# A change to a kernel

A Trainium2 kernel in raw Bass for eight cores. Each change is traced through the code before it is run; then its result is given, and at the end why.

## The reference

~~~python
import jax, jax.numpy as jnp
from jax import lax
import numpy as np
D_MODEL = 1024
BATCH = 8
SEQ = 2048
DEPTH = 1
DEC_BATCH = 128
DEC_SEQ = 1
PAST_LEN = 16384
PAGE_SIZE = 128
D_MIX = D_MODEL
HEAD_DIM = 64
D_A = D_MIX // 2
D_B = D_MIX - D_A
N_GROUPS_A = D_A // HEAD_DIM
N_GROUPS_B = D_B // HEAD_DIM
K_A = 31
K_B = 3
D_FF = 2816
D_IN = 2 * D_A + 3 * D_B
LN_EPS = 1e-5
ALPHA = (2 * DEPTH) ** 0.25
BETA = (8 * DEPTH) ** -0.25
kernel_name = "hybrid_conformer_shortconv_decoder_step"
def layer_norm(x, g, b):
    xf = x.astype(jnp.float32)
    mu = jnp.mean(xf, axis=-1, keepdims=True)
    var = jnp.mean(jnp.square(xf - mu), axis=-1, keepdims=True)
    return ((xf - mu) * lax.rsqrt(var + LN_EPS)).astype(x.dtype) * g + b
def swiglu(x, w_gate, w_up, w_down):
    return (jax.nn.silu(x @ w_gate) * (x @ w_up)) @ w_down
def causal_depthwise(ctx, new, w):
    k = w.shape[0]
    full = jnp.concatenate([ctx, new], axis=1)
    out = lax.conv_general_dilated(
        full, w[:, None, :], window_strides=(1,), padding='VALID',
        dimension_numbers=('NWC', 'WIO', 'NWC'), feature_group_count=w.shape[1])
    return out, full[:, full.shape[1] - (k - 1):]
def token_mixers(h, ctx_a, ctx_b, w_in, b_in, w_dw_a, b_dw_a, ln_conv_g, ln_conv_b, w_dw_b, w_o, b_o):
    z = h @ w_in + b_in
    a_val, a_gate, g_b, g_c, b_val = jnp.split(
        z, [D_A, 2 * D_A, 2 * D_A + D_B, 2 * D_A + 2 * D_B], axis=-1)
    u = a_val * jax.nn.sigmoid(a_gate)
    ua, new_ctx_a = causal_depthwise(ctx_a, u, w_dw_a)
    ua = jax.nn.silu(layer_norm(ua + b_dw_a, ln_conv_g, ln_conv_b))
    v = g_c * b_val
    vb, new_ctx_b = causal_depthwise(ctx_b, v, w_dw_b)
    ub = g_b * vb
    out = jnp.concatenate([ua, ub], axis=-1) @ w_o + b_o
    return out, new_ctx_a, new_ctx_b
def trunk_layer(x, ctx_a, ctx_b, ln_f1_g, ln_f1_b, f1_wg, f1_wu, f1_wd,
                w_in, b_in, w_dw_a, b_dw_a, ln_conv_g, ln_conv_b, w_dw_b, w_o, b_o,
                ln_mix_g, ln_mix_b, f2_wg, f2_wu, f2_wd, ln_f2_g, ln_f2_b):
    x = layer_norm(ALPHA * x + 0.5 * swiglu(x, f1_wg, f1_wu, f1_wd), ln_f1_g, ln_f1_b)
    m, new_a, new_b = token_mixers(x, ctx_a, ctx_b, w_in, b_in, w_dw_a, b_dw_a,
                                   ln_conv_g, ln_conv_b, w_dw_b, w_o, b_o)
    x = layer_norm(ALPHA * x + m, ln_mix_g, ln_mix_b)
    x = layer_norm(ALPHA * x + 0.5 * swiglu(x, f2_wg, f2_wu, f2_wd), ln_f2_g, ln_f2_b)
    return x, new_a, new_b
def setup_inputs(seed: int = 0) -> dict:
    key = jax.random.key(seed)
    ks = iter(jax.random.split(key, 32))
    f32 = jnp.float32
    def nrm(shape, scale):
        return jax.random.normal(next(ks), shape, f32) * scale
    def gain(shape):
        return 1.0 + nrm(shape, 0.02)
    L = DEPTH
    return {
        "x_prompt": nrm((BATCH, SEQ, D_MODEL), 1.0),
        "x_sample": nrm((DEC_BATCH, DEC_SEQ, D_MODEL), 1.0),
        "state_conv_a": nrm((L, DEC_BATCH, K_A - 1, D_A), 0.5),
        "state_conv_b": nrm((L, DEC_BATCH, K_B - 1, D_B), 0.5),
        "ln_f1_g": gain((L, D_MODEL)),
        "ln_f1_b": nrm((L, D_MODEL), 0.02),
        "f1_wg": nrm((L, D_MODEL, D_FF), D_MODEL ** -0.5),
        "f1_wu": nrm((L, D_MODEL, D_FF), D_MODEL ** -0.5),
        "f1_wd": nrm((L, D_FF, D_MODEL), BETA * D_FF ** -0.5),
        "w_in": nrm((L, D_MODEL, D_IN), D_MODEL ** -0.5),
        "b_in": nrm((L, D_IN), 0.02),
        "w_dw_a": nrm((L, K_A, D_A), K_A ** -0.5),
        "b_dw_a": nrm((L, D_A), 0.02),
        "ln_conv_g": gain((L, D_A)),
        "ln_conv_b": nrm((L, D_A), 0.02),
        "w_dw_b": nrm((L, K_B, D_B), K_B ** -0.5),
        "w_o": nrm((L, D_MIX, D_MODEL), BETA * D_MIX ** -0.5),
        "b_o": nrm((L, D_MODEL), 0.02),
        "ln_mix_g": gain((L, D_MODEL)),
        "ln_mix_b": nrm((L, D_MODEL), 0.02),
        "f2_wg": nrm((L, D_MODEL, D_FF), D_MODEL ** -0.5),
        "f2_wu": nrm((L, D_MODEL, D_FF), D_MODEL ** -0.5),
        "f2_wd": nrm((L, D_FF, D_MODEL), BETA * D_FF ** -0.5),
        "ln_f2_g": gain((L, D_MODEL)),
        "ln_f2_b": nrm((L, D_MODEL), 0.02),
    }
def reference(x_prompt, x_sample, state_conv_a, state_conv_b,
              ln_f1_g, ln_f1_b, f1_wg, f1_wu, f1_wd,
              w_in, b_in, w_dw_a, b_dw_a, ln_conv_g, ln_conv_b, w_dw_b, w_o, b_o,
              ln_mix_g, ln_mix_b, f2_wg, f2_wu, f2_wd, ln_f2_g, ln_f2_b):
    yp, ys = x_prompt, x_sample
    pa_list, pb_list, sa_list, sb_list = [], [], [], []
    for l in range(DEPTH):
        params = (ln_f1_g[l], ln_f1_b[l], f1_wg[l], f1_wu[l], f1_wd[l],
                  w_in[l], b_in[l], w_dw_a[l], b_dw_a[l], ln_conv_g[l], ln_conv_b[l],
                  w_dw_b[l], w_o[l], b_o[l], ln_mix_g[l], ln_mix_b[l],
                  f2_wg[l], f2_wu[l], f2_wd[l], ln_f2_g[l], ln_f2_b[l])
        ctx_a0 = jnp.zeros((yp.shape[0], K_A - 1, D_A), yp.dtype)
        ctx_b0 = jnp.zeros((yp.shape[0], K_B - 1, D_B), yp.dtype)
        yp, pa, pb = trunk_layer(yp, ctx_a0, ctx_b0, *params)
        ys, sa, sb = trunk_layer(ys, state_conv_a[l], state_conv_b[l], *params)
        pa_list.append(pa); pb_list.append(pb); sa_list.append(sa); sb_list.append(sb)
    new_conv_a_prompt = jnp.stack(pa_list)
    new_conv_b_prompt = jnp.stack(pb_list)
    new_conv_a_sample = jnp.stack(sa_list)
    new_conv_b_sample = jnp.stack(sb_list)
    return (yp, ys, new_conv_a_prompt, new_conv_b_prompt, new_conv_a_sample, new_conv_b_sample)
~~~

## The kernel

This version passes the check below. Parts that the changes do not touch are left out, as marked.

~~~python
import contextlib
import numpy as np
import concourse.bass as bass
import concourse.mybir as mybir
from concourse.bass_utils import run_bass_kernel_spmd
F32 = mybir.dt.float32
BF16 = mybir.dt.bfloat16
AF = mybir.ActivationFunctionType
ALU = mybir.AluOpType
AX = mybir.AxisListType
D = 1024
FF = 2816
NFC = FF // 128
KC = D // 128
DA = 512
DIN = 2560
NIC = DIN // 128
SEQ = 2048
NS = 16
KA = 31
KB = 3
NCORE = 8
BLK = 1024
NTB = (BLK, BLK + NS)
ALPHA = float(2.0 ** 0.25)
EPS = 1e-5
NSLOT = 4
C_BIN = 0
C_WA = C_BIN + NIC
C_BA = C_WA + 4 * KA
C_LG = C_BA + 4
C_LB = C_LG + 4
C_WB = C_LB + 4
C_MK = C_WB + 4 * KB
C_BP = C_MK + 16
NCST = C_BP + 32
UW = 1056
class _Op:
    __slots__ = ("eng", "fn", "deps", "dma", "idx", "inc", "waits", "count")
class Prog:
    ENGS = ("pe", "act", "dve", "pool", "sp")
    def __init__(self, nc, stack):
        self.nc = nc
        self.stack = stack
        self.ops = []
        self.lastw = {}
        self.readers = {}
        self.dma_cnt = {}
        self.sems = {}
        self.eng_ops = {e: [] for e in self.ENGS}
        self.spot = {}
        self.near = {}
    def place(self, token, region, lo, size):
        self.spot[token] = (region, lo, lo + size)
    def meets(self, token):
        if token not in self.spot:
            return ()
        if token not in self.near:
            (r, lo, hi) = self.spot[token]
            self.near[token] = [o for o, (r2, lo2, hi2) in self.spot.items()
                                if r2 == r and lo2 < hi and lo < hi2 and o[0] != token[0]]
        return self.near[token]
    def sem(self, name):
        if name not in self.sems:
            self.sems[name] = self.stack.enter_context(self.nc.semaphore(name))
        return self.sems[name]
# ... lines 67 to 180 left out
WORDER = [4, 0, 5, 1, 6, 2, 7, 3, 12, 16, 13, 17, 8, 14, 18, 9, 15, 19, 10, 11]
NXS = 5
NXB = 2
def build_nc():
    nc = bass.Bass("TRN2", target_bir_lowering=False)
    dt = nc.dram_tensor
    def din(name, shape):
        return dt(name, list(shape), F32, kind="ExternalInput").ap()
    def dout(name, shape):
        return dt(name, list(shape), F32, kind="ExternalOutput").ap()
# ... lines 191 to 221 left out
    with stack:
        def sb(name, shape, dtype):
            return stack.enter_context(nc.sbuf_tensor("sb_" + name, list(shape), dtype))
        P = Prog(nc, stack)
# ... lines 226 to 248 left out
        RH = sb("RH", [128, NFC * NTB[1]], BF16)
        RW = sb("RW", [128, NFC * D], BF16)
        RHF = RH[:].bitcast(F32)
        RWF = RW[:].bitcast(F32)
# ... lines 253 to 260 left out
        Z = RHF[:, o:o + 4096].rearrange("p (q c) -> p q c", q=8)
# ... lines 262 to 287 left out
        UV = RWF[:, o // 4:o // 4 + 1028]
# ... lines 289 to 297 left out
        def small(name, n, parts):
            nonlocal o
            v = RWF[:, o // 4:o // 4 + n]
            for j in range(parts):
                P.place((name, j), "W", o + j * (4 * n // parts), 4 * n // parts)
            o += 4 * n
            return v
# ... lines 305 to 308 left out
        CB = small("CB", 128, 1).rearrange("p (c t) -> p c t", c=4)
# ... lines 310 to 313 left out
        ps = stack.enter_context(nc.psum_tensor("ps", [128, 8 * 512], F32))
        psb = ps[:].bitcast(BF16)
        def pst(b, n=1):
            return tuple(("ps", b + i) for i in range(n))
        def bank(b, n=1):
            return slice(b * 512, (b + n) * 512)
        def cc(col):
            return cst[:, col:col + 1]
# ... lines 322 to 328 left out
        def tiles_of(b):
            t = [(i, i * 128, 128) for i in range(8)]
            return t + [(8, BLK, NS)] if b == 1 else t
        def groups_of(b):
            return [(0, 512), (512, 512)] if b == 0 else [(0, 352), (352, 344), (696, NTB[1] - 696)]
        def over(b, tok0, n):
            return [t0 for (_, t0, nn) in tiles_of(b) if t0 < tok0 + n and t0 + nn > tok0]
        def groups_at(b, tok0, n):
            return [g0 for (g0, nn) in groups_of(b) if g0 < tok0 + n and g0 + nn > tok0]
        def xT_rhs(b, k, tok0, n):
            if b == 1:
                return xT1[:, k, tok0:tok0 + n]
            q = tok0 // 256
            return xT0[:, q, k, 0:n] if n <= 256 else xT0[:, q:q + n // 256, k, :]
        def xT_tile(b, tok0, n):
            if b == 1:
                return xT1[:, :, tok0:tok0 + n]
            return xT0[:, tok0 // 256, :, tok0 % 256:tok0 % 256 + n]
        def split_ps(tok0, n):
            if tok0 + n <= BLK:
                return [(tok0, n, 0)]
            m = BLK - tok0
            return [(tok0, m, 0), (BLK, n - m, m)]
# ... lines 352 to 360 left out
        def fetch_one():
            i = state["fetched"]
            if i >= len(stream):
                return
            state["fetched"] += 1
            s_ = i % NSLOT
            src, w_ = stream[i]
            P.op("pool", lambda e: e.dma_start(out=ring[:, s_, 0:w_], in_=src, max_dma_last_dim=8192),
                 writes=[("ring", s_)], dma="ring%d" % s_)
        def next_slot():
            i = state["used"]
            state["used"] += 1
            assert i < state["fetched"]
            return i % NSLOT
        def refill():
            while state["fetched"] < state["done"] + NSLOT and state["fetched"] < len(stream):
                fetch_one()
        def chunk_done(b, tok0):
            if tok0 == groups_of(b)[-1][0]:
                state["done"] += 1
        def new_xq():
            s_ = state["xq"] % NXS
            state["xq"] += 1
            return s_
        def rows(kind, b, tok0, n):
            if kind == "x":
                return xp[b * BLK + tok0: b * BLK + tok0 + n, :] if tok0 < BLK else xs_in
            return xkeep[kind][b][tok0:tok0 + n, :]
        def load_rows(kind, b, tile, after=()):
            (t, tok0, n) = tile
            s_ = new_xq()
            src = xkeep[0][b][t:BLK:8, :] if kind == 0 and t < 8 else rows(kind, b, tok0, n)
            rd = list(after)
            if kind != "x":
                rd += [("xk", kind, b, t_) for t_ in (range(8) if kind == 0 and t < 8 else [t])]
            P.op("sp", lambda e: e.dma_start(out=xq[:n, s_, :], in_=src), reads=rd, writes=[("xq", s_)], dma="xq%d" % s_)
            return s_
        def store_rows(dst, tok, s_, n, co=slice(0, D), nm=""):
            P.op("sp", lambda e: e.dma_start(out=dst, in_=xq[:n, s_, co]), reads=[("xq", s_)], writes=[tok],
                 dma="st%d%s" % (s_, nm))
        def load_ln(idx, slot, after=()):
            P.op("sp", lambda e: e.dma_start(out=lnb[:, slot, :], in_=lnbc[idx]), reads=list(after), writes=[("lnb", slot)],
                 dma="c_ln%d" % slot)
        def load_consts(after):
            P.op("sp", lambda e: e.dma_start(out=ident[:], in_=identd), reads=after, writes=["ident"], dma="c_ident")
            P.op("sp", lambda e: e.dma_start(out=cst[:], in_=cstd), writes=["cst"], dma="c_cst")
            P.op("pool", lambda e: e.dma_start(out=wv[:], in_=wvd), writes=["wv"], dma="c_wv")
        def use_consts():
            P.op("dve", lambda e: e.tensor_copy(out=ident_bf[:], in_=ident[:]), reads=["ident"], writes=["ident_bf"])
            for h in range(2):
                P.op("dve", lambda e, h=h: e.tensor_scalar(out=hbg[:, 4 * h:4 * h + 4],
                                                           in0=cst[:, C_BIN + 4 - 4 * h:C_BIN + 8 - 4 * h], scalar1=0.5,
                                                           scalar2=None, op0=ALU.mult), reads=["cst"], writes=["hbg"])
        def rstd_a(n, sl, eps, mv, tg):
            P.op("dve", lambda e: e.tensor_scalar(out=mv[:n, sl, 4:5], in0=mv[:n, sl, 1:2], scalar1=eps, scalar2=None,
                                                  op0=ALU.add), reads=[("mv" + tg, sl)], writes=[("mv1" + tg, sl)])
            P.op("pool", lambda e: e.tensor_tensor(out=mv[:n, sl, 2:3], in0=mv[:n, sl, 4:5], in1=neghalf[:n, 0:1], op=ALU.pow),
                 reads=[("mv1" + tg, sl), "neghalf"], writes=[("mv2" + tg, sl)])
        def rstd_b(n, sl, mv, tg):
            P.op("dve", lambda e: e.scalar_tensor_tensor(out=mv[:n, sl, 3:4], in0=mv[:n, sl, 0:1], scalar=-1.0,
                                                          in1=mv[:n, sl, 2:3], op0=ALU.mult, op1=ALU.mult),
                 reads=[("mv" + tg, sl), ("mv2" + tg, sl)], writes=[("mv3" + tg, sl)])
# ... lines 423 to 438 left out
        def bn_half(c, h):
            s_, n, sl = c["s"], c["n"], c["sl"]
            P.op("dve", lambda e: e.bn_stats(out=stt[:n, sl, h, :], in_=xq[:n, s_, h * 512:(h + 1) * 512]),
                 reads=[("xq", s_)], writes=[("stt", sl, h)])
# ... lines 443 to 454 left out
        def invert(c):
            n, sl = c["n"], c["sl"]
            P.op("dve", lambda e: e.reciprocal(out=mv[:n, sl, 2:3], in_=mv[:n, sl, 4:5]), reads=[("mv1", sl)],
                 writes=[("mv2", sl)])
        def ln_gain(c, h0=0, h1=2, slot=0):
            s_, n, sl = c["s"], c["n"], c["sl"]
            co = slice(h0 * 512, h1 * 512)
            P.op("dve", lambda e: e.scalar_tensor_tensor(out=xq[:n, s_, co], in0=xq[:n, s_, co], scalar=mv[:n, sl, 0:1],
                                                         in1=lnb[:n, slot, co], op0=ALU.subtract, op1=ALU.mult),
                 reads=[("xq", s_), ("mv", sl), ("lnb", slot)], writes=[("xq", s_)])
        def ln_shift(c, slot=1, h0=0, h1=2):
            s_, n, sl = c["s"], c["n"], c["sl"]
            co = slice(h0 * 512, h1 * 512)
            P.op("dve", lambda e: e.scalar_tensor_tensor(out=xq[:n, s_, co], in0=xq[:n, s_, co], scalar=mv[:n, sl, 2:3],
                                                         in1=lnb[:n, slot, co], op0=ALU.mult, op1=ALU.add),
                 reads=[("xq", s_), ("mv2", sl), ("lnb", slot)], writes=[("xq", s_)])
        def new_xb(c):
            c["xb"] = state["xb"] % NXB
            state["xb"] += 1
            return c["xb"]
        def shift_bf(c):
            s_, n, sl = c["s"], c["n"], c["sl"]
            x_ = new_xb(c)
            P.op("dve", lambda e: e.scalar_tensor_tensor(out=xb[:n, x_, :], in0=xq[:n, s_, :], scalar=mv[:n, sl, 2:3],
                                                         in1=lnb[:n, 1, :], op0=ALU.mult, op1=ALU.add),
                 reads=[("xq", s_), ("mv2", sl), ("lnb", 1)], writes=[("xb", x_)])
        def cast_rows(c):
            s_, n = c["s"], c["n"]
            x_ = new_xb(c)
            P.op("act", lambda e: e.activation(out=xb[:n, x_, :], in_=xq[:n, s_, :], func=AF.Identity),
                 reads=[("xq", s_)], writes=[("xb", x_)])
        def turn(c):
            b, tok0, n, x_ = c["b"], c["tok0"], c["n"], c["xb"]
            P.op("sp", lambda e: e.dma_start_transpose(out=xT_tile(b, tok0, n), in_=xb[:n, x_, :]),
                 reads=[("xb", x_)], writes=[("xT", b, tok0)], dma="tr%d" % x_)
        def turn_pe(c, bk):
            b, tok0, n, x_ = c["b"], c["tok0"], c["n"], c["xb"]
            def pe(e):
                ins = None
                for k in range(KC):
                    ins = e.transpose(out=psb[:, bk * 1024 + k * n: bk * 1024 + (k + 1) * n],
                                      in_=xb[:n, x_, k * 128:(k + 1) * 128], identity=ident_bf[:n, :n])
                return ins
# ... lines 498 to 501 left out
        def row_matmuls(e, n, yb, nk, lhs, rhs, halves=(0, 1), only=None):
            ins = None
            for f in only or range(nk):
                j = f % 4
                for h in halves:
                    if n == 128:
                        ins = e.matmul(ps[:n, bank(yb + h)], lhsT=lhs(f), rhs=rhs(f, h), start=(f == 0), stop=(f == nk - 1))
                    else:
                        ins = e.matmul(ps[32 * j:32 * j + n, bank(yb + h)], lhsT=lhs(f), rhs=rhs(f, h),
                                       start=(f < 4), stop=(f >= nk - 4), tile_position=(0, 32 * j))
            return ins
        def pair_matmuls(b, slot, tok0, n, banks, k0=0, k1=KC, halves=(0, 1), toks=None):
            def pe(e):
                ins = None
                for h, bk in zip(halves, banks):
                    for k in range(k0, k1):
                        cw = (h * KC + k) * 128
                        out = ps[:, bk * 512: bk * 512 + n]
                        if b == 0 and n > 256:
                            out = out.rearrange("p (q t) -> p q t", t=256)
                        ins = e.matmul(out, lhsT=ring[:, slot, cw:cw + 128], rhs=xT_rhs(b, k, tok0, n),
                                       start=(k == 0), stop=(k == KC - 1))
                return ins
# ... lines 525 to 530 left out
        def new_pair():
            if state.pop("other", None):
                return 2
            p_ = state["up"] % 2
            state["up"] += 1
            return p_
        def u_out(b, f, tok0, n, p_, name=None):
            bg, bu = 2 * p_, 2 * p_ + 1
            P.op("act", lambda e: e.activation(out=sg[:, p_ % 2, :n], in_=ps[:, bg * 512: bg * 512 + n], func=AF.Silu),
                 reads=[("ps", bg)], writes=[("sg", p_ % 2)])
            P.op("dve", lambda e: e.tensor_tensor(out=hT[:, f, tok0:tok0 + n], in0=sg[:, p_ % 2, :n],
                                                  in1=ps[:, bu * 512: bu * 512 + n], op=ALU.mult),
                 reads=[("sg", p_ % 2), ("ps", bu)], writes=[("hT", f, tok0 if name is None else name)])
# ... lines 544 to 549 left out
                def it(f=f, tok0=tok0, n=n):
                    if f not in slots:
                        slots[f] = next_slot()
                        refill()
                    p_ = new_pair()
                    pair_matmuls(b, slots[f], tok0, n, (2 * p_, 2 * p_ + 1))
                    chunk_done(b, tok0)
                    return lambda: u_out(b, f, tok0, n, p_)
                its.append(it)
            return its
        def run(items, sides):
            for i, it in enumerate(items):
                out = it()
                for th in sides.get((i, 0), ()):
                    th()
                out()
                for th in sides.get(i, ()):
                    th()
        def spread(sides, at, ths):
            for i, th in zip(at, ths):
                sides.setdefault(i, []).append(th)
        def load_wd(which, i):
            P.op("pool", lambda e: e.dma_start(
                out=wd[:, 2 * i:2 * i + 2, :],
                in_=wdd[which][2 * i * 128:(2 * i + 2) * 128, :].rearrange("(f p) d -> p f d", p=128)),
                writes=[("wd", i)], dma="wd%d" % i)
        def load_xT(gi, k0, k1):
            P.op("pool", lambda e: e.dma_start(out=xT1[:, k0:k1, gi * 512:(gi + 1) * 512], in_=xpT[gi][:, k0:k1, :]),
                 writes=[("xTk", 1, gi, k) for k in range(k0, k1)], dma="xT%d_%d" % (gi, k0))
        def load_xsT():
            P.op("pool", lambda e: e.dma_start(out=xT1[:, :, BLK:BLK + NS], in_=xsT), writes=[("xTs", 1)], dma="xTs")
        def d_order(b):
            ts = tiles_of(b)
            return ts[:2] + ts[8:] + ts[2:8]
# ... lines 584 to 600 left out
                        def pe(e, a=a, m=m, bk=bk):
                            ins = None
                            for f in range(NFC):
                                ins = e.matmul(ps[:, bk * 512:bk * 512 + m], lhsT=lhs(f), rhs=wd[:, f, a:a + m], start=(f == 0),
                                               stop=(f == NFC - 1))
                            return ins
# ... lines 607 to 637 left out
                def one(c=c, yb=yb, root=root):
                    ln_z(c, yb, 2.0 * ALPHA)
                    ln_stats(c, 4.0 * EPS, on_act=root)
                def two(c=c, root=root):
                    ln_gain(c, slot=2 if last else 0)
                    if root:
                        invert(c)
                def three(c=c):
                    if last:
                        (t, tok0, n) = c["t"], c["tok0"], c["n"]
                        ln_shift(c)
                        dst = yp[b * BLK + t:(b + 1) * BLK:8, :] if t < 8 else ys
                        store_rows(dst, ("y", b, t), c["s"], n)
                    else:
                        shift_bf(c)
                        turn(c)
                def four(c=c):
                    (t, tok0, n) = c["t"], c["tok0"], c["n"]
                    if not last:
                        ln_shift(c, 2)
                        store_rows(rows(0, b, tok0, n), ("xk", 0, b, t), c["s"], n)
# ... lines 659 to 666 left out
        def d_loads(b, which, cnt, after=()):
            return [load_rows(1 if which else "x", b, tl_, after) for tl_ in d_order(b)[:cnt]]
        def a_items(b, order):
            its = []
            slots = {}
            last_g = groups_of(b)[-1][0]
            for (ch, gi) in order:
                (tok0, n) = groups_of(b)[gi]
                def it(ch=ch, gi=gi, tok0=tok0, n=n):
                    if ch not in slots:
                        slots[ch] = next_slot()
                    p_ = new_pair()
                    bg, bv = 2 * p_, 2 * p_ + 1
                    pair_matmuls(b, slots[ch], tok0, n, (bg, bv))
                    chunk_done(b, tok0)
                    if gi == 0:
                        refill()
                    def out():
                        P.op("act", lambda e: e.activation(out=sg[:, p_ % 2, :n], in_=ps[:, bg * 512: bg * 512 + n], func=AF.Tanh,
                                                           scale=0.5, bias=hbg[:, ch:ch + 1]),
                             reads=[("ps", bg), "hbg"], writes=[("sg", p_ % 2)])
                        P.op("act", lambda e: e.activation(out=vb[:, p_, :n], in_=ps[:, bv * 512: bv * 512 + n], func=AF.Identity,
                                                           scale=0.5, bias=hbg[:, 4 + ch:5 + ch]),
                             reads=[("ps", bv), "hbg"], writes=[("vb", p_)])
                        for (t_, m, o_) in split_ps(tok0, n):
                            if t_ < BLK:
                                dst = U_bf[:, ch, :, 4 + t_ // 8:4 + (t_ + m) // 8]
                                tok = ("Ubf", ch, tok0)
                                ab = [v.rearrange("p (m s) -> p s m", s=8) for v in (sg[:, p_ % 2, o_:o_ + m], vb[:, p_, o_:o_ + m])]
                            else:
                                dst = USb[:, ch, :m]
                                tok = ("US", ch)
                                ab = [sg[:, p_ % 2, o_:o_ + m], vb[:, p_, o_:o_ + m]]
                            P.op("dve", lambda e, dst=dst, ab=ab: e.scalar_tensor_tensor(
                                out=dst, in0=ab[0], scalar=1.0, in1=ab[1], op0=ALU.add, op1=ALU.mult),
                                reads=[("vb", p_), ("sg", p_ % 2)], writes=[tok])
                        if tok0 == last_g:
                            he = BLK - tok0
                            P.op("dve", lambda e: e.scalar_tensor_tensor(
                                out=halo[:, ch, 2:32], in0=sg[:, p_ % 2, he - 30:he], scalar=1.0,
                                in1=vb[:, p_, he - 30:he], op0=ALU.add, op1=ALU.mult),
                                reads=[("vb", p_), ("sg", p_ % 2)], writes=[("haloA", ch)])
                            if b == 1:
                                P.op("dve", lambda e: e.scalar_tensor_tensor(
                                    out=aS[:, ch, :], in0=USb[:, ch, :], scalar=cc(C_WA + ch * KA + 30), in1=redS[:, ch, :],
                                    op0=ALU.mult, op1=ALU.add),
                                    reads=[("US", ch), ("redS", ch), "cst"], writes=[("aS", ch)])
                                P.op("dve", lambda e: e.tensor_scalar(out=aS[:, ch, :], in0=aS[:, ch, :], scalar1=cc(C_BA + ch),
                                                                      scalar2=None, op0=ALU.add),
                                     reads=[("aS", ch), "cst"], writes=[("aS", ch)])
                            rep_out(b, ch)
                    return out
                its.append(it)
            return its
        def a_begin(b):
            P.op("dve", lambda e: e.tensor_copy(out=U_bf[:, :, :, 0:4].rearrange("p c s m -> p c m s"),
                                                in_=halo[:, :, 0:32].rearrange("p c (m s) -> p c m s", s=8)),
                 reads=[("haloA", c) for c in range(4)], writes=[("Ubf", c, "h") for c in range(4)])
        def rep_out(b, ch):
            P.op("sp", lambda e: e.dma_start(out=uscr[ch].rearrange("(p x) -> p x", p=128),
                                             in_=U_bf[:, ch, :, :].rearrange("p s m -> p (s m)")),
                 reads=[("Ubf", ch, g0) for (g0, _) in groups_of(b)] + [("Ubf", ch, "h")],
                 writes=[("uscr", ch)], dma="us%d" % ch)
        def rep_in(ch):
            sl = ch % 2
            src = uscr[ch].rearrange("(g q m) -> q g m", g=8, q=128)
            P.op("sp", lambda e: e.dma_start(out=R2[:, sl, :, :], in_=src), reads=[("uscr", ch)], writes=[("R2", sl)],
                 dma="r2_%d" % sl)
# ... lines 735 to 738 left out
            def part(h):
                def f(e):
                    ins = None
                    for c in range(4 * h, 4 * h + 4):
                        ins = e.activation(out=out[:, :, c, :], in_=src, func=AF.Identity, scale=cc(C_MK + c))
                    return ins
                P.op("act", f, reads=["wv", "cst", "warm"], writes=[("wc", sl, h)])
            def piece(h, eng):
                P.op(eng, lambda e: e.tensor_tensor(
                    out=out[:, 10 * h:10 * h + 10], in0=src[:, 10 * h:10 * h + 10].unsqueeze(2).to_broadcast([128, 10, 16, 8]),
                    in1=cst[:, C_MK:C_MK + 16].unsqueeze(1).unsqueeze(3).to_broadcast([128, 10, 16, 8]), op=ALU.mult),
                    reads=["wv", "cst", "warm"], writes=[("wc", sl, 2 * h), ("wc", sl, 2 * h + 1)])
# ... lines 751 to 755 left out
            def go():
                def pe(e):
                    ins = None
                    for g in range(4):
                        for j in range(5):
                            a = (g * 5 + j) * 128
                            ins = e.matmul(ps[:, bk * 512 + g * 128: bk * 512 + (g + 1) * 128], lhsT=wcs[ws][:, a:a + 128],
                                           rhs=R2[:, sl, 4 * h + g, j:j + 128], start=(j == 0), stop=(j == 4))
                    return ins
                P.op("pe", pe, reads=[("wc", ws, q) for q in range(4)] + [("R2", sl)], writes=pst(bk))
            def out():
                def f(e):
                    ins = None
                    for g in range(4):
                        ins = e.activation(out=accP[:, al, g * 128:(g + 1) * 128], in_=ps[:, bk * 512 + g * 128: bk * 512 + (g + 1) * 128],
                                           func=AF.Identity, bias=cc(C_BP + 4 * i + g))
                    return ins
                P.op("act", f, reads=list(pst(bk)) + ["cst"], writes=[("accP", al)])
            def flip():
                def pe(e):
                    ins = None
                    for g in range(4):
                        ins = e.transpose(out=ps[:, tbk * 512 + g * 128: tbk * 512 + (g + 1) * 128],
                                          in_=accP[:, al, g * 128:(g + 1) * 128], identity=ident[:, :])
                    return ins
                P.op("pe", pe, reads=[("accP", al), "ident"], writes=pst(tbk))
            def put():
                P.op("act", lambda e: e.activation(
                    out=Z[:, :, i * 64:(i + 1) * 64],
                    in_=ps[:, bank(tbk)].rearrange("p (k q) -> p q k", q=8), func=AF.Identity),
                    reads=pst(tbk), writes=[("Zc", i)])
# ... lines 787 to 825 left out
            def tap(j):
                P.op("dve", lambda e: e.scalar_tensor_tensor(out=aV[:, :], in0=UV[:, j:j + BLK], scalar=cc(wb + j),
                                                             in1=aV[:, :], op0=ALU.mult, op1=ALU.add),
                     reads=uvr + [("UV", "h"), ("aV",), "cst"], writes=[("aV",)])
                if j == 2:
                    P.op("dve", lambda e: e.tensor_copy(out=halo[:, ch, 32:34], in_=UV[:, BLK:BLK + 2]), reads=uvr,
                         writes=[("haloB", ch)])
# ... lines 833 to 850 left out
        def b_items(b, at, sides):
            its = []
            ng = len(groups_of(b))
            for (kind, ch) in (("v", 0), ("v", 1), ("g", 0), ("v", 2), ("g", 1), ("v", 3), ("g", 2), ("g", 3)):
                hold = {}
                for gi, (tok0, n) in enumerate(groups_of(b)):
                    def it(kind=kind, ch=ch, gi=gi, tok0=tok0, n=n, hold=hold):
                        if gi == 0:
                            hold["slot"] = next_slot()
                        out = (v_item if kind == "v" else g_item)(b, hold["slot"], ch, gi, tok0, n)
                        chunk_done(b, tok0)
                        if gi == 0:
                            refill()
                        return out
                    its.append(it)
                end = at + len(its) - 1
                if kind == "v" and ch == 0:
                    spread(sides, [end, end, (end + 1, 0)], conv3(b, 0))
                if kind == "g" and ch < 3:
                    spread(sides, [end, end, (end + 1, 0)], conv3(b, ch + 1))
            return its
# ... lines 872 to 875 left out
            def s1(i):
                if i < 8:
                    return
                def pe(e):
                    ins = None
                    for ch in range(4):
                        ins = e.transpose(out=ps[:NS, 4 * 512 + ch * 128: 4 * 512 + (ch + 1) * 128], in_=aS[:, ch, :],
                                          identity=ident[:, :])
                    return ins
                P.op("pe", pe, reads=[("aS", ch) for ch in range(4)] + ["ident"], writes=pst(4))
            def at(i):
                if i < 8:
                    return Z[:, i, :], allz, Z[:, i, :], ("Zp", i), 128
                return ps[:NS, bank(4)], list(pst(4)), Z[:NS, 0, :], ("Zp", 0), NS
            def stats(i):
                (src, rt, dst, wt, n) = at(i)
                sl = i % 2
                P.op("dve", lambda e: e.bn_stats(out=sttc[:n, sl, :], in_=src), reads=rt, writes=[("sttc", sl)])
                P.op("dve", lambda e: e.bn_aggr(out=mvc[:n, sl, 0:2], in_=sttc[:n, sl, :]), reads=[("sttc", sl)],
                     writes=[("mvc", sl)])
                rstd_a(n, sl, EPS, mvc, "c")
            def gain(i):
                (src, rt, dst, wt, n) = at(i)
                sl = i % 2
                P.op("dve", lambda e: e.scalar_tensor_tensor(out=dst, in0=src, scalar=mvc[:n, sl, 0:1],
                                                             in1=lnb[:n, 2, 0:DA], op0=ALU.subtract, op1=ALU.mult),
                     reads=list(rt) + [("mvc", sl), ("lnb", 2)], writes=[wt])
            def shift(i):
                (src, rt, dst, wt, n) = at(i)
                sl = i % 2
                P.op("dve", lambda e: e.scalar_tensor_tensor(out=dst, in0=dst, scalar=mvc[:n, sl, 2:3],
                                                             in1=lnb[:n, 2, DA:2 * DA], op0=ALU.mult, op1=ALU.add),
                     reads=[wt, ("mv2c", sl), ("lnb", 2)], writes=[wt])
            def silu(i):
                (src, rt, dst, wt, n) = at(i)
                q = i % 3
                P.op("act", lambda e: e.activation(out=cs[:n, q, :], in_=dst, func=AF.Silu), reads=[wt], writes=[("cs", q)])
            def s2(i):
                (t, tok0, n) = tl[i]
                q, pb2 = i % 3, 6 + i % 2
                def pe2(e):
                    ins = None
                    for ch in range(4):
                        ins = e.transpose(out=psb[:, pb2 * 1024 + ch * n: pb2 * 1024 + (ch + 1) * n],
                                          in_=cs[:n, q, ch * 128:(ch + 1) * 128], identity=ident_bf[:n, :n])
                    return ins
                P.op("pe", pe2, reads=[("cs", q), "ident_bf"], writes=pst(pb2))
            def copy(i):
                (t, tok0, n) = tl[i]
                pb2 = 6 + i % 2
                P.op("act", lambda e: e.activation(
                    out=cat[b][:, 0:4, tok0:tok0 + n],
                    in_=psb[:, pb2 * 1024: pb2 * 1024 + 4 * n].rearrange("p (k n) -> p k n", k=4), func=AF.Identity),
                    reads=pst(pb2), writes=[("cat%d" % b, ch, tok0) for ch in range(4)])
            def within(i, f):
                if 0 <= i < nt:
                    f(i)
            def mk(i):
                def step():
                    within(i - 4, copy)
                    within(i - 1, shift)
                    within(i - 1, silu)
                    within(i, s1)
                    within(i - 3, s2)
                    within(i, stats)
                    within(i, gain)
                return step
            return [mk(i) for i in range(nt + 4)]
        def s3_steps(b, yb):
            tl = tiles_of(b)
            nt = len(tl)
            ctx = {}
            def s3(i):
                (t, tok0, n) = tl[i]
                def pe(e):
                    return row_matmuls(e, n, yb[i % len(yb)], KC, lambda k: cat[b][:, k, tok0:tok0 + n],
                                       lambda k, h: wo[:, k, h * 512:(h + 1) * 512])
                gs = [BLK] if t == 8 else [g0 for (g0, _) in groups_of(b)]
                P.op("pe", pe, reads=[("cat%d" % b, k, t0) for k in range(4) for t0 in [tok0]]
                     + [("cat%d" % b, k, g0) for k in range(4, 8) for g0 in gs] + ["wo"], writes=pst(yb[i % len(yb)], 2))
            def get(i):
                (t, tok0, n) = tl[i]
                ctx[i] = {"b": b, "t": t, "tok0": tok0, "n": n, "s": load_rows(0, b, tl[i])}
            def zed(i, parts):
                ln_z(ctx[i], yb[i % len(yb)], ALPHA, parts=parts)
            def stats(i):
                ln_stats(ctx[i], EPS)
            def tail(i):
                (t, tok0, n) = tl[i]
                ln_gain(ctx[i])
                ln_shift(ctx[i])
                store_rows(rows(1, b, tok0, n), ("xk", 1, b, t), ctx[i]["s"], n)
            return (tl, get, s3, zed, stats, tail, lambda i: cast_rows(ctx[i]), lambda i, bk: turn(ctx[i]))
        def state_load():
            P.op("sp", lambda e: e.dma_start(out=sast, in_=scaT), writes=[("sast", 0)], dma="sald")
            P.op("sp", lambda e: e.dma_start(out=CB[:, :, :], in_=scbT), writes=[("CB", 0)], dma="sbld")
        def state_steps():
            def mk(ch):
                def step():
                    w30 = cst[:, C_WA + ch * KA:C_WA + ch * KA + 30].unsqueeze(1).to_broadcast([128, NS, 30])
                    P.op("dve", lambda e: e.tensor_tensor(
                        out=prod.rearrange("p (s j) -> p s j", j=30),
                        in0=sast[:, ch, :].rearrange("p (s j) -> p s j", j=30), in1=w30, op=ALU.mult),
                        reads=[("sast", 0), "cst"], writes=[("prod", 0)])
                    P.op("dve", lambda e: e.tensor_reduce(out=redS[:, ch, :], in_=prod.rearrange("p (s j) -> p s j", j=30),
                                                          axis=AX.X, op=ALU.add), reads=[("prod", 0)], writes=[("redS", ch)])
                return step
            return [mk(ch) for ch in range(4)]
        def old_states():
            P.op("sp", lambda e: e.dma_start(out=nas3, in_=sca3[:, 1:30, :]), dma="st_nas0")
            P.op("sp", lambda e: e.dma_start(out=nbs3, in_=scb3[:, 1:2, :]), dma="st_nbs0")
        def out_steps():
            P.op("sp", lambda e: e.dma_start(out=hal, in_=halo[:, :, 2:34]), reads=[("haloA", c) for c in range(4)]
                 + [("haloB", c) for c in range(4)], dma="st_hal")
            P.op("sp", lambda e: e.dma_start(out=us, in_=USb), reads=[("US", c) for c in range(4)], dma="st_us")
            P.op("sp", lambda e: e.dma_start(out=vs, in_=VSb), reads=[("VS", c) for c in range(4)], dma="st_vs")
        def cold_items():
            its = u_items(0)
            slots = {}
            def first():
                P.op("dve", lambda e: e.memset(wc0[:, 0:640], 0.0), writes=["warm"])
                def warm(e):
                    ins = None
                    for _ in range(22):
                        ins = e.matmul(ps[:, bank(7)], lhsT=wc0[:, 512:640], rhs=wc0[:, 0:512], start=True, stop=True)
                    return ins
                P.op("pe", warm, reads=["warm"], writes=pst(7))
                for h in range(2):
                    P.op("sp", lambda e, h=h: e.dma_start(out=xq[:, h, :], in_=wgu[0][0][:, h * KC * 128:(h + 1) * KC * 128]),
                         writes=[("xq", h)], dma="xq%d" % h)
                state["fetched"] = 1
                for q in range(4):
                    P.op("pool", lambda e, q=q: e.dma_start(out=xT0[:, q, :, :].rearrange("p k t -> p (k t)"),
                                                            in_=xpq[q].rearrange("p k t -> p (k t)"), max_dma_last_dim=8192),
                         writes=[("xTk", 0, q // 2, k) for k in range(4 * (q % 2), 4 * (q % 2) + 4)], dma="xTq%d" % q)
                    if q == 0:
                        fetch_one()
                for _ in range(NSLOT - 2):
                    fetch_one()
                P.op("dve", lambda e: e.tensor_copy(out=ring[:, 0, 0:KC * 128], in_=xq[:, 0, :]), reads=[("xq", 0)],
                     writes=[("ringh", 0)])
                P.op("act", lambda e: e.activation(out=ring[:, 0, KC * 128:2 * KC * 128], in_=xq[:, 1, :], func=AF.Identity),
                     reads=[("xq", 1)], writes=[("ringh", 1), ("ring", 0)])
                return lambda: None
            def part(f, q):
                def it():
                    if f not in slots:
                        slots[f] = next_slot()
                    p_ = new_pair()
                    pair_matmuls(0, slots[f], 256 * q, 256, (2 * p_, 2 * p_ + 1),
                                 toks=[("ringh", 0), ("ringh", 1), ("ring", slots[f]), ("xTk", 0, q // 2, 4 * (q % 2))])
                    if q == 3:
                        chunk_done(0, 512)
                    def out():
                        u_out(0, f, 256 * q, 256, p_, 512 * (q // 2))
                        if q == 3 and f == 1:
                            refill()
                    return out
                return it
            first()
            return [part(f, q) for q in range(4) for f in range(2)] + its[4:]
        pre = {}
        sides = {}
        spread(sides, range(8, 8 + 33, 3), [(lambda i=i: load_wd(0, i)) for i in range(11)])
        spread(sides, [15, 21], [lambda: load_consts([("hT", 5, 0)]), use_consts])
        spread(sides, [24, 24, 24], [lambda: load_ln(0, 0, [("hT", 9, 0)]), lambda: load_ln(1, 1), lambda: load_ln(6, 2)])
        spread(sides, [34], [lambda: pre.update(x=d_loads(0, 0, 3, [("hT", 14, 512)]))])
        spread(sides, [36], [lambda: P.op("dve", lambda e: e.scalar_tensor_tensor(
            out=lnb[:, 2, :], in0=lnb[:, 2, :], scalar=1.0 / ALPHA, in1=lnb[:, 1, :], op0=ALU.mult, op1=ALU.add),
            reads=[("lnb", 1), ("lnb", 2)], writes=[("lnb", 2)])])
        run(cold_items(), sides)
        for gi in range(2):
            load_xT(gi, 0, 4)
            load_xT(gi, 4, 8)
        load_xsT()
        left = d_phase(0, 0, pre["x"], False)
        sides = {}
        spread(sides, [0, 1, 2, 3], left)
        spread(sides, [10], [lambda: P.op("pool", lambda e: e.dma_start(out=wo[:, :, :], in_=wod.rearrange("(k p) d -> p k d", p=128)),
                                          writes=["wo"], dma="wo")])
        spread(sides, [56], [lambda: pre.update(x=d_loads(1, 0, 3))])
        run(u_items(1), sides)
        left = d_phase(1, 0, pre["x"], False)
        def spread_conv(sides, at, gens, banks, tbanks):
            for i in range(8):
                go, out, flip, put = conv(i, banks[i % len(banks)], tbanks[i % len(tbanks)])
                if gens[i]:
                    spread(sides, gens[i], conv_w(i)[0 if len(gens[i]) == 4 else 1])
                for (m, th) in [(at[i], go), ((at[i] + 1, 0), out), ((at[i] + 2, 0), flip), (at[i] + 2, put)]:
                    spread(sides, [m], [th])
                if i in (1, 3):
                    spread(sides, [at[i]], [lambda i=i: rep_in(i // 2 + 2)])
        def spread_s1(sides, at, steps):
            spread(sides, at, steps)
        def spread_s3(sides, b, at, yb, tb, lag=4, cl=2, ahead=2):
            (tl, get, s3, zed, stats, tail, cast, trn) = s3_steps(b, yb)
            assert len(at) == len(tl)
            ev = []
            for i, m in enumerate(at):
                ev.append((m - ahead, 9, lambda i=i: get(i)))
                ev.append(((m, 0), 0, lambda i=i: s3(i)))
                if tl[i][2] == 128:
                    ev.append((m, 7, lambda i=i: zed(i, (0,))))
                else:
                    ev.append((m, 7, lambda i=i: zed(i, (0,))))
                    m += 1
                    ev.append((m, 7, lambda i=i: zed(i, (1, 2))))
                    ev.append((m + 1, 3.5, lambda i=i: zed(i, (3,))))
                ev.append((m + 1, 4, lambda i=i: stats(i)))
                ev.append((m + 2, 5, lambda i=i: tail(i)))
                ev.append((m + cl, 5.5, lambda i=i: cast(i)))
                ev.append((m + cl, 5.6, lambda i=i: trn(i, 0)))
            for (m, _, th) in sorted(ev, key=lambda v: v[1]):
                spread(sides, [m], [th])
        a_begin(0)
        sides = {}
        spread(sides, [0, 1, 2, 3], left)
        main = a_items(0, [(0, 0), (1, 0), (0, 1), (1, 1), (2, 0), (2, 1), (3, 0), (3, 1)])
        main += b_items(0, 8, sides)
        spread(sides, [4, 5], [lambda: rep_in(0), lambda: rep_in(1)])
        spread_conv(sides, [10, 11, 12, 14, 15, 16, 18, 19],
                    [(4, 5), (6, 7), (8, 9), (11, 12), (12, 13), (13, 14), (14, 15, 15, 16), (16, 16, 17, 17)],
                    (4, 5), (6, 7))
        spread(sides, [17, 17, 19, 19, 20, 20], conv_w(2)[2] + conv_w(0)[2] + conv_w(1)[2])
        spread(sides, [8, 14, 16, 18], [state_load, lambda: load_ln(7, 2), lambda: load_ln(2, 0), lambda: load_ln(3, 1)])
        spread(sides, [13, 15, 16, 17], state_steps())
        st = s1_steps(0)
        spread_s1(sides, [22, 23], st[:2])
        run(main, sides)
        a_begin(1)
        sides = {}
        main = a_items(1, [(c, g) for c in range(4) for g in range(3)])
        main += b_items(1, 12, sides)
        spread_s1(sides, [0, 1, 3, 4, 6, 7, 9, 10, 12, 13], st[2:])
        spread_s3(sides, 0, [10, 12, 14, 16, 19, 22, 24, 27], (4,), (7,), 6, 3)
        spread(sides, [6, 9], [lambda: rep_in(0), lambda: rep_in(1)])
        spread_conv(sides, [12, 14, 16, 18, 21, 24, 27, 30],
                    [None, None, None] + [range(a, a + 4) for a in (13, 17, 20, 23, 26)], (6,), (7,))
        run(main, sides)
        sides = {}
        spread_s1(sides, range(13), s1_steps(1))
        spread_s3(sides, 1, [11, 13, 14, 16, 18, 19, 21, 23, 25], (4,), (6, 7), 4, 3, 3)
        spread(sides, [25], [out_steps])
        spread(sides, [14, 36], [lambda: load_ln(4, 2), lambda: load_ln(5, 1)])
        spread(sides, [2, 4, 6, 8, 10, 28, 30, 32, 34, 37, 40],
               [(lambda i=i: load_wd(1, i)) for i in (0, 1, 2, 3, 9, 4, 5, 6, 7, 8, 10)])
        spread(sides, [41], [lambda: pre.update(x=d_loads(0, 1, 3))])
        state["other"] = True
        run(u_items(0), sides)
        left = d_phase(0, 1, pre["x"], True)
        sides = {}
        spread(sides, [0, 1, 2], left)
        spread(sides, [10], [old_states])
        spread(sides, [56], [lambda: pre.update(x=d_loads(1, 1, 3))])
        run(u_items(1), sides)
        d_phase(1, 1, pre["x"], True)
        P.finalize()
    return nc
_NC_CACHE = {}
def _prep_weights(inputs):
    f32 = np.float32
    def tile_cols(w, nchunk):
        return np.ascontiguousarray(w.reshape(KC, 128, nchunk, 128).transpose(2, 1, 0, 3))
    out = {}
    for i, (g, u, d) in enumerate((("f1_wg", "f1_wu", "f1_wd"), ("f2_wg", "f2_wu", "f2_wd"))):
        tg = tile_cols(np.asarray(inputs[g][0], f32), NFC)
        tu = tile_cols(np.asarray(inputs[u][0], f32), NFC)
        out["wgu%d" % (i + 1)] = np.ascontiguousarray(np.stack([tg, tu], axis=2).reshape(NFC, 128, 2 * KC * 128))
        out["wd%d" % (i + 1)] = np.ascontiguousarray(np.asarray(inputs[d][0], f32))
    out["win"] = np.ascontiguousarray(tile_cols(np.asarray(inputs["w_in"][0], f32), NIC)[WORDER].transpose(1, 0, 2, 3)
                                      .reshape(128, NIC * KC * 128))
    out["wo"] = np.ascontiguousarray(np.asarray(inputs["w_o"][0], f32))
    ln = [inputs[k][0] for k in ("ln_f1_g", "ln_f1_b", "ln_mix_g", "ln_mix_b", "ln_f2_g", "ln_f2_b", "b_o")]
    out["lnbc"] = np.ascontiguousarray(np.broadcast_to(np.stack(ln).astype(f32)[:, None, :], (7, 128, D)).copy())
    lnc = np.concatenate([np.asarray(inputs["ln_conv_g"][0], f32), np.asarray(inputs["ln_conv_b"][0], f32)])
    out["lnbc"] = np.concatenate([out["lnbc"], np.broadcast_to(lnc[None, None, :], (1, 128, D))], axis=0)
    cst = np.zeros((128, NCST), f32)
    cst[:, C_BIN:C_BIN + NIC] = np.asarray(inputs["b_in"][0], f32).reshape(NIC, 128).T
    wa = np.asarray(inputs["w_dw_a"][0], f32)
    cst[:, C_WA:C_WA + 4 * KA] = wa.reshape(KA, 4, 128).transpose(2, 1, 0).reshape(128, 4 * KA)
    cst[:, C_BA:C_BA + 4] = np.asarray(inputs["b_dw_a"][0], f32).reshape(4, 128).T
    cst[:, C_LG:C_LG + 4] = np.asarray(inputs["ln_conv_g"][0], f32).reshape(4, 128).T
    cst[:, C_LB:C_LB + 4] = np.asarray(inputs["ln_conv_b"][0], f32).reshape(4, 128).T
    wb = np.asarray(inputs["w_dw_b"][0], f32)
    cst[:, C_WB:C_WB + 4 * KB] = wb.reshape(KB, 4, 128).transpose(2, 1, 0).reshape(128, 4 * KB)
    cst[:, C_MK:C_MK + 16] = np.repeat(np.eye(16, dtype=f32), 8, axis=0)
    ba = np.asarray(inputs["b_dw_a"][0], f32).reshape(32, 16)
    cst[:, C_BP:C_BP + 32] = np.repeat(ba.T, 8, axis=0)
    wv = np.zeros((16, 8, 32, 5, 8), f32)
    wa32 = wa.reshape(KA, 32, 16)
    for s_ in range(8):
        for j in range(5):
            for q in range(8):
                k = 8 * j + s_ - q - 2
                if 0 <= k < KA:
                    wv[:, s_, :, j, q] = wa32[k].T
    out["wv"] = np.ascontiguousarray(wv.reshape(128, 8, 160))
    out["cst"] = cst
    out["ident"] = np.eye(128, dtype=f32)
    return out
def kernel(**inputs):
    f32 = np.float32
    if "nc" not in _NC_CACHE:
        _NC_CACHE["nc"] = build_nc()
    nc = _NC_CACHE["nc"]
    shared = _prep_weights(inputs)
    x_prompt = np.asarray(inputs["x_prompt"], f32)
    x_sample = np.asarray(inputs["x_sample"], f32)
    sca = np.asarray(inputs["state_conv_a"], f32)[0]
    scb = np.asarray(inputs["state_conv_b"], f32)[0]
    in_maps = []
    for c in range(NCORE):
        m = dict(shared)
        m["xp"] = np.ascontiguousarray(x_prompt[c])
        m["xpT"] = np.ascontiguousarray(x_prompt[c][BLK:].reshape(2, 512, KC, 128).transpose(0, 3, 2, 1))
        m["xpq"] = np.ascontiguousarray(x_prompt[c][:BLK].reshape(4, 256, KC, 128).transpose(0, 3, 2, 1))
        m["xsT"] = np.ascontiguousarray(x_sample[c * NS:(c + 1) * NS, 0, :].reshape(NS, KC, 128).transpose(2, 1, 0))
        m["xs"] = np.ascontiguousarray(x_sample[c * NS:(c + 1) * NS, 0, :])
        m["sca"] = np.ascontiguousarray(sca[c * NS:(c + 1) * NS].reshape(NS * 30, DA))
        m["scaT"] = np.ascontiguousarray(m["sca"].reshape(NS * 30, 4, 128).transpose(2, 1, 0))
        m["scbT"] = np.ascontiguousarray(scb[c * NS:(c + 1) * NS].reshape(NS * 2, 4, 128).transpose(2, 1, 0))
        m["scb"] = np.ascontiguousarray(scb[c * NS:(c + 1) * NS].reshape(NS * 2, DA))
        in_maps.append(m)
    res = run_bass_kernel_spmd(nc, in_maps, core_ids=list(range(NCORE)))
    r = res.results
    y_prompt = np.stack([r[c]["yp"] for c in range(NCORE)]).astype(f32)
    y_sample = np.concatenate([r[c]["ys"] for c in range(NCORE)], axis=0).reshape(NCORE * NS, 1, D).astype(f32)
    hal = np.stack([r[c]["hal"].transpose(2, 1, 0).reshape(32, DA) for c in range(NCORE)])
    nap = np.ascontiguousarray(hal[:, 0:30])[None].astype(f32)
    nbp = np.ascontiguousarray(hal[:, 30:32])[None].astype(f32)
    usl = [r[c]["us"].transpose(2, 1, 0).reshape(NS, 1, DA) for c in range(NCORE)]
    vsl = [r[c]["vs"].transpose(2, 1, 0).reshape(NS, 1, DA) for c in range(NCORE)]
    nas = np.concatenate([np.concatenate([r[c]["nas"].reshape(NS, 29, DA), usl[c]], axis=1) for c in range(NCORE)],
                         axis=0)[None].astype(f32)
    nbs = np.concatenate([np.concatenate([r[c]["nbs"].reshape(NS, 1, DA), vsl[c]], axis=1) for c in range(NCORE)],
                         axis=0)[None].astype(f32)
    return (y_prompt, y_sample, nap, nbp, nas, nbs)
~~~

## The check

Each version is built for the chip and then run in the instruction-level simulator with its race detector on. The run must end, and the outputs must be finite and agree with the reference within bounds. A version can fail by a data race, a semaphore race, a deadlock, NaN or inf, wrong values, a read of memory that it has not written, or a refusal by the build. The simulator fills memory that was never written with NaN and refuses most reads of bytes that still belong to an earlier tile. The race detector takes semaphore waits and drains, with what follows from them, as order. Queue order serves between TensorE's matmuls and transposes, except in the row-tile case below; on another engine it does not order a compute instruction's write after an earlier compute instruction's read, whatever the distance. It also counts as data races, when nothing orders them, two engines on one PSUM bank and 32-partition quadrant, reads included; two matmuls from different row tiles of one tiling mode into one bank and quadrant; and two Pool instructions in which different Q7 cores both read or both write the same 16 partitions, the cores being counted from each operand's start partition. A wait on an engine's compute instruction covers its earlier compute instructions. Most reads of SBUF or PSUM bytes last written under another tensor's name are refused, padding included.

## Change 1, to the kernel above

~~~diff
--- before.py
+++ after.py
@@ -1100,17 +1100,17 @@
         spread(sides, [8, 14, 16, 18], [state_load, lambda: load_ln(7, 2), lambda: load_ln(2, 0), lambda: load_ln(3, 1)])
         spread(sides, [13, 15, 16, 17], state_steps())
         st = s1_steps(0)
-        spread_s1(sides, [22, 23], st[:2])
+        spread_s1(sides, [23], st[:1])
         run(main, sides)
         a_begin(1)
         sides = {}
         main = a_items(1, [(c, g) for c in range(4) for g in range(3)])
         main += b_items(1, 12, sides)
-        spread_s1(sides, [0, 1, 3, 4, 6, 7, 9, 10, 12, 13], st[2:])
+        spread_s1(sides, [0, 1, 2, 4, 5, 7, 8, 10, 11, 13, 14], st[1:])
         spread_s3(sides, 0, [10, 12, 14, 16, 19, 22, 24, 27], (4,), (7,), 6, 3)
         spread(sides, [6, 9], [lambda: rep_in(0), lambda: rep_in(1)])
-        spread_conv(sides, [12, 14, 16, 18, 21, 24, 27, 30],
-                    [None, None, None] + [range(a, a + 4) for a in (13, 17, 20, 23, 26)], (6,), (7,))
+        spread_conv(sides, [15, 16, 18, 21, 23, 26, 28, 31],
+                    [None, None, None] + [range(a, a + 4) for a in (16, 19, 22, 24, 27)], (6,), (7,))
         run(main, sides)
         sides = {}
         spread_s1(sides, range(13), s1_steps(1))
~~~

### Trace

1. Hunks, in order.
 - `spread_s1(sides, [23], st[:1])`: step 1 of block 0's LN pipeline leaves the first run. Touches Z, `mvc`, `sttc`, `cs`.
 - `[0, 1, 2, 4, 5, 7, 8, 10, 11, 13, 14], st[1:]`: steps 1 to 11 go in the second run. Touches Z, `cs`, `cat0`, banks 6 and 7.
 - `spread_conv` for block 1: go positions become 15, 16, 18, 21, 23, 26, 28, 31, and weight builds start at 16, 19, 22, 24, 27. Touches `wcs`, `R2`, `accP`, bank 6, bank 7, Z.

2. Counts. `s1_steps(0)` returns `[mk(i) for i in range(nt + 4)]`, with nt = 8, so 12 steps. `st[:1]` gives one and `st[1:]` gives 11, matching 11 positions, so `zip` drops none. The first run has 8 + 16 = 24 items, so key 23 exists. The second has 12 + 24 = 36; the last conv event is `put` at 31 + 2 = 33, below 36. Every thunk is issued.

3. Is Z complete at step 0? Block 0's last conv go is at 19, with `flip` at (21, 0) and `put` at 21. Step 0 at 23 does `stats(0)` and `gain(0)`, after all eight `put`s. Later steps only move later, and no `Zc` write comes before the second run's `put(0)` at 15 + 2 = 17.

4. Does block 1's conv overwrite Z too early? The last uses are `shift(7)` and `silu(7)` in step 8, which is `st[1:][7]`, at position 10. `put(0)` follows at 17. Whether `Zp` and `Zc` tokens meet depends on placement lines left out, but another chain exists: `flip` writes bank 7 after `copy(7)` read it, `copy(7)` follows `s2(7)`, which reads `cs` from `silu(7)`; `put(0)` reads that flip's output. That chain is ordered by the printed `reads`/`writes`.

5. Banks 6 and 7 against s2. `pb2 = 6 + i % 2`. `s2(6)` is step 9 at 11 and its `copy` step 10 at 13; `s2(7)` is at 13 on bank 7, `copy(7)` at 14. `go(0)` on bank 6 is at 15 and `flip(0)` on bank 7 at (17, 0). So there is no interleaving at all, and the `("ps", b)` tokens carry the order between engines that the Trainium skill's collision rule demands.

6. Conv against itself, since 15 and 16 are now adjacent while every old gap was at least 2. `run` issues item, `(i, 0)` thunks, `out()`, then `i` thunks. `out(0)` at (16, 0) reads bank 6 before `go(1)` at 16 rewrites it. At (17, 0) the list holds `flip(0)` then `out(1)`, so even one `accP` slot would be read before its rewrite. `put(0)` at 17 reads bank 7 before `flip(1)` at (18, 0). `go(2)` at 18 follows `out(1)` at (17, 0). The first run uses gaps of 1 with two banks; here the single bank is covered by the emission order just shown.

7. Weights. The body of `conv_w` is left out; the prebuilds `conv_w(2)[2]`, `conv_w(0)[2]`, `conv_w(1)[2]` suggest three slots. Under that reading build 3 (16 to 19) follows `go(0)` at 15 and precedes `go(3)` at 21; build 4 (19 to 22) follows `go(1)` at 16 and precedes 23; build 5 (22 to 25) follows 18 and precedes 26; build 6 (24 to 27) follows 21 and precedes 28; build 7 (27 to 30) follows 23 and precedes 31. Each range has length 4, so the same `conv_w(i)[0]` variant is selected as before.

8. R2. `rep_in(0)` and `rep_in(1)` stay at 6 and 9, after `rep_out` of items 2 and 5. `rep_in(2)` is appended at 16 behind `go(1)`, the last reader of slot 0, and serves `go(4)` at 23. `rep_in(3)` at 21 sits behind `go(3)` and serves `go(6)` at 28. Their `uscr` sources come from items 8 and 11. DMAs on `r2_0` and `r2_1` are separated by the conv reads between them.

9. Does s3 read `cat0` before it is written? `copy(i)` is step i + 4, at 4, 5, 7, 8, 10, 11, 13, 14 for tiles 0 to 7. `s3(i)` is at (10, 0), (12, 0), (14, 0), (16, 0), (19, 0), (22, 0), (24, 0), (27, 0). Every copy precedes its reader; tile 3 for instance is 8 before 16.

10. Constants. `lnb` slot 2 holds row 7 from the first run's 14 until `load_ln(4, 2)` in the third run, so steps out to 14 still see it. Block 1's s1 begins in the third run, after `put(7)` at 33.

11. Forecast: the change moves existing thunks, adds no instruction and keeps every producer ahead of its consumer. The riskiest access is `go(1)` reusing bank 6 one item after `go(0)`, closed by `((at[i] + 1, 0), out)`. What stays unseen includes `finalize` and the slot choice in `conv`. A pass is expected.

Verdict before the run: it passes the check (chance of passing: 94 in 100).

### Result

The version passed the check.

## Why change 1 passed

A near version produced NaN or inf:

~~~text
NonfiniteError: ps has 117 nan elements, 0.17852783203125%
~~~

From that version to this one:

~~~diff
--- before.py
+++ after.py
@@ -1110,6 +1110,6 @@
         spread_s3(sides, 0, [10, 12, 14, 16, 19, 22, 24, 27], (4,), (7,), 6, 3)
         spread(sides, [6, 9], [lambda: rep_in(0), lambda: rep_in(1)])
-        spread_conv(sides, [12, 14, 16, 18, 21, 24, 27, 30],
-                    [None, None, None] + [range(a, a + 4) for a in (13, 17, 20, 23, 26)], (6,), (7,))
+        spread_conv(sides, [15, 16, 18, 21, 23, 26, 28, 31],
+                    [None, None, None] + [range(a, a + 4) for a in (16, 19, 22, 24, 27)], (6,), (7,))
         run(main, sides)
         sides = {}
~~~

The risk is PSUM bank reuse by emission order. In block 0's LN pipeline `s2(i)` writes bank `6 + i % 2`, and `copy(i)` reads it one step later. Block 1's convolution writes bank 6 with `go` and bank 7 with `flip`.

With the new LN positions, `s2(6)` is at 11 and `copy(6)` at 13; `s2(7)` is at 13 and `copy(7)` at 14. The line `[15, 16, 18, 21, 23, 26, 28, 31]` puts `go(0)` at 15 and `flip(0)` at (17, 0), after both copies.

The near version kept the start at 12. There `go(0)` filled bank 6 between `s2(6)` and `copy(6)`, and `flip(0)` at (14, 0) filled bank 7 before `copy(7)`. The copies then read fp32 sums through the bf16 view `psb`. Tokens order such accesses as emitted, so the result is wrong data rather than a race.

The message fits: 117 is 0.17852783203125% of 65536, which is 128 partitions times the 512 bf16 values of one copy. About one in 512 would be NaN or inf if the low halves were random bits. The read was likely `copy(6)`.

The original kernel also had `go(0)` at 12, but its `copy(6)` was at 12 too, and `spread_s1` is called before `spread_conv`. The rule comes from the code's emission order.

On a chip. No chip run of this version is shown, and a pass in the simulator leaves that open.

The trace in hindsight. The forecast was right. Step 5 decided it: `s2(6)` at 11, `copy(6)` at 13, `copy(7)` at 14, `go(0)` at 15 and `flip(0)` at (17, 0) all recount correctly.

Step 11 ranks wrongly: "The riskiest access is `go(1)` reusing bank 6". The near version shows the riskiest is `go(0)` and `flip(0)` against the pending LN copies. No other step's numbers are false.

Steps 4, 7 and 8 rested in part on left-out placement, slot choice and `conv` bodies. The pass settles for the checker that the weight slots, `R2` and `accP` reuse work at these positions.

To carry over. When a schedule change moves a two-step producer and reader of a PSUM bank, list the emission positions of every other writer of that bank and check that none falls between the write and its read; dependency tokens follow emission order and will not restore the intended data.
